# A change to a kernel

A Trainium2 kernel in raw Bass. Each change is traced through the code before it is run; then its result is given, and at the end why.

## The inputs

From the reference program:

~~~python
D_MODEL = 1024
BATCH = 1
SEQ = 256
DEPTH = 2
HEAD_DIM = 64
BRANCH_WIDTH = D_MODEL
N_BRANCH = 3
SSM_INNER = BRANCH_WIDTH
SSM_HEAD_DIM = 64
SSM_HEADS = SSM_INNER // SSM_HEAD_DIM
SSM_GROUPS = 4
SSM_HEADS_PER_GROUP = SSM_HEADS // SSM_GROUPS
SSM_STATE = 128
SSM_CONV_DIM = SSM_INNER + 2 * SSM_GROUPS * SSM_STATE
CONV_WIDTH = 4
SSD_CHUNK = 128
SWA_HEADS = BRANCH_WIDTH // HEAD_DIM
SWA_KV_HEADS = 4
SWA_GROUP = SWA_HEADS // SWA_KV_HEADS
SWA_WINDOW = 128
SWA_BLOCK = 128
FOX_HEADS = BRANCH_WIDTH // HEAD_DIM
FOX_BLOCK = 128
ROPE_THETA = 10000.0
NORM_EPS = 1e-6
IN_SIZES = (SSM_CONV_DIM, SSM_INNER, SSM_HEADS,
            SWA_HEADS * HEAD_DIM, SWA_KV_HEADS * HEAD_DIM, SWA_KV_HEADS * HEAD_DIM, BRANCH_WIDTH,
            FOX_HEADS * HEAD_DIM, FOX_HEADS * HEAD_DIM, FOX_HEADS * HEAD_DIM, FOX_HEADS, BRANCH_WIDTH,
            N_BRANCH * D_MODEL)
N_IN = sum(IN_SIZES)
DEPTH_2 = 1
MEM_LEN = 256
SSM_WIDTH = 512
SSM_GROUP = 16
SSM_STATE_2 = 64
def setup_inputs(seed=0):
    out = dict(first_inputs(seed))
    for name, value in second_inputs(seed + 1).items():
        if name != "x":
            out[name + "_2"] = value
    return out
def setup_inputs(seed=0):
    import zlib
    import numpy as np
    out = dict(_drawn_inputs(seed))
    spreads = {}
    factors = {'sinks': 3.731,
     'g_mem_2': 8.0,
     'lam_re_2': 64.0,
     'log_dt_2': 173.504,
     'c_im_2': 28.816,
     'g_q_2': 26.126,
     'g_k_2': 35.378,
     'g_qm_2': 6.594,
     'g_km_2': 7.961,
     'b_group_2': 52.976,
     'b_expert_2': 36.951,
     'lam_im_2': 8.0,
     'b_re_2': 8.0,
     'b_im_2': 8.0,
     'c_re_2': 8.0,
     'w_glu_2': 4.385,
     'g_ffn_2': 6.909}
    for name, (base, spread) in spreads.items():
        noise = np.random.default_rng([zlib.crc32(name.encode()), seed]).standard_normal(out[name].shape)
        drawn = base * np.exp(spread * noise) if base else spread * noise
        out[name] = __import__('jax').numpy.asarray(drawn.astype(out[name].dtype))
    for name, factor in factors.items():
        out[name] = (out[name] * factor).astype(out[name].dtype)
    return out
~~~

## The kernel

This version passes the check below. Parts that the changes do not touch are left out, as marked.

~~~python
from contextlib import ExitStack
from dataclasses import dataclass
import numpy as np
import concourse.bass as bass
from concourse import mybir
F32 = mybir.dt.float32
F32R = mybir.dt.float32r
BF16 = mybir.dt.bfloat16
I32 = mybir.dt.int32
ALU = mybir.AluOpType
ACT = mybir.ActivationFunctionType
AX = mybir.AxisListType.X
ADD, SUB, MUL, MAX, MIN = ALU.add, ALU.subtract, ALU.mult, ALU.max, ALU.min
P = 128
D = 1024
S = 256
T = S // P
KD = D // P
# ... lines 19 to 23 left out
LAYERS = 2
AHEAD = 3
PK = 2
CH = 512
# ... lines 28 to 33 stand in the diff
KVH = 4
# ... lines 35 to 41 left out
EXP, FF = 32, 512
NGRP, EPG = 4, 8
MORE = 3
# ... lines 45 to 48 left out
RING, LOOK = 8, 6
# ... lines 50 to 57 left out
UNITS = [(t, h) for t in range(T) for q in range(0, HEADS, 4) for h in (q, q + 1)]
# ... lines 59 to 69 left out
    for _ in main:
        pass
def run(steps):
    for _ in steps:
        pass
def idle(n):
    for _ in range(n):
# ... lines 77 to 82 left out
    def __call__(self, sem, by=1):
# ... lines 84 to 87 left out
        self.engine, self.sem, self.n = engine, sem, {}
        self.last = None
    def did(self, inst, sem=None, value=None):
        sem = self.sem if sem is None else sem
        if value is None:
            value = self.n.get(sem.name, 0) + 1
        self.n[sem.name] = value
        inst.then_inc(sem, 1)
        self.last = (sem, value)
    def prev(self):
        sem, value = self.last
        self.engine.wait_ge(sem, value)
class Banks:
    def __init__(self, slots):
        self.slots, self.at = slots, 0
# ... lines 103 to 117 left out
class Chunk:
    name: tuple
    lhs: tuple
    src: object
    n_k: int
    n: int
    out: str
    dst: object = None
    scale: object = None
    bias: object = None
    first: bool = False
# ... lines 129 to 134 stand in the diff
        starts = {}
        def sb(name, cols, dt=F32):
            starts[name] = -(-nc.sbuf_base // 32) * 32
            return ctx.enter_context(nc.sbuf_tensor(name, [P, cols], dt))
        def over_tile(name, cols, tile, skip=0, dt=F32R):
            return nc.alloc_sbuf_tensor_at(name, [P, cols], dt, offset=starts[tile] + 4 * skip)
        def sem(name):
            return ctx.enter_context(nc.semaphore(name))
        own_act, own_dve, own_pool = sem("act"), sem("dve"), sem("pool")
        in_consts, in_x, in_rows, in_mem, in_pos = (sem("in_" + n) for n in ("consts", "x", "rows", "mem", "pos"))
# ... lines 145 to 163 stand in the diff
        m_hi, m_lo, m_used = sem("m_hi_made"), sem("m_lo_made"), sem("m_used")
# ... lines 165 to 171 stand in the diff
        y_hi, y_lo = sb("y_hi", KD * S, F32R), sb("y_lo", KD * S, F32R)
        merged = sb("merged", T * D)
        R = [sb(f"r{i}", T * D) for i in range(11)]
# ... lines 175 to 181 stand in the diff
        maskbf = sb("masks_bf16", 3 * P, BF16)
# ... lines 183 to 186 left out
        ident, upto, ones_gt = consts[:, 0:128], consts[:, 128:256], consts[:, 256:512]
        ones, above = consts[:, 256:384], consts[:, 384:512]
        causal01 = consts[:, 128:256]
        causal_mask, window_mask = maskbf[:, 0:P], maskbf[:, P:3 * P]
        def tok(ap):
            return ap.rearrange("p (t c) -> p t c", t=T)
# ... lines 193 to 196 left out
        hT = tuple(by_k(a[:, :], KD) for a in (h_hi, h_lo))
        yT = tuple(by_k(a[:, :], KD) for a in (y_hi, y_lo))
        h_all, y_all = (by_k(over_tile(n + "_all", KD * S, n + "_hi", 0, F32)[:, :], KD) for n in ("h", "y"))
        at = [0]
# ... lines 201 to 211 stand in the diff
        es_b = stat(T * HEADS)
# ... lines 213 to 227 left out
        COLS1, COLS2 = d["cols_at"][0:2], d["cols_at"][2]
        ROWS1, ROWS2 = d["rows_at"][0:2], d["rows_at"][2]
        scaled_splits = [0]
        def split(tag, src, pair, n_k, ready=None, heads=None, col0=None, whole=False):
            scaled_splits[0] += col0 is not None and not whole
            return Split(tag, src, pair, n_k, ready, heads, col0, scaled_splits[0], whole)
        def cols_of(tag, w, c0, n, dst3, dcol, kind="plain", scale=None, lhs=hT, whole=False):
            got = []
            for o in range(0, n, CH):
                m = min(CH, n - o)
                got.append(Chunk((tag, o // CH), lhs, w[:, c0 + o:c0 + o + m], KD, m, kind,
                                 dst=lambda t, o=o, m=m: dst3[:, t, dcol + o:dcol + o + m], scale=scale, whole=whole))
            return got
        def mix_of(tag, y3, n_k, wg, wp, bias, first, lhs=None, **ready):
# ... lines 242 to 257 left out
        xbc = [tok(R[0][:, :]), tok(R[1][:, :])]
        za, kvb, qb, zb = tok(R[2][:, :]), tok(R[7][:, 0:D]), tok(R[6][:, :]), tok(R[8][:, :])
        cq, ck, cv, zc = (tok(R[i][:, :]) for i in range(4))
        y_a, y_b, y_c = (tok(R[i][:, :]) for i in (5, 8, 3))
# ... lines 262 to 272 left out
        q_rot = tok(R[9][:, :])
# ... lines 274 to 291 stand in the diff
                              gb[:, g0 + i * D:g0 + (i + 1) * D], i == 0, **ready)
# ... lines 293 to 310 left out
        def mix2(i, tag, y, wup, first=False, **ready):
            return mix_of((tag, 2), y, 4, w2[:, GATES2 + i * D:GATES2 + (i + 1) * D], d[wup], None, first, **ready)
        e2["memory"] = mix2(1, "dsa", y_dsa, "w_up_dsa", True, heads="dsa")
        e2["ssm"] = mix2(2, "mem", y_m, "w_up_mem", heads="mem")
# ... lines 315 to 333 stand in the diff
            return 8 if x == 0 else UNITS_OF if x < BLOCKS else 4
        def unit_halves(u):
            tiles = w_halves + [(y_hi, y_lo), (y_hi, y_lo), (h_hi, h_lo), (h_hi, h_lo)]
            hi, lo = tiles[u % RING]
# ... lines 338 to 345 left out
        ht = [tok(over_tile(f"ht_{n}", T * D, f"r{2 + i}")[:, :]) for i, n in enumerate(("hi", "lo"))]
        xt = [tuple(by_k(over_tile(f"xt_{n}{i}", KD * 2 * P, f"r{4 + 2 * i + j}")[:, :], KD) for j, n in enumerate(("hi", "lo"))) for i in range(2)]
# ... lines 348 to 363 left out
        row_i = bias_rows[1][:, 4:4 + 2 * PAIRS].bitcast(I32)
# ... lines 365 to 375 stand in the diff
        @block.tensor
        def tensor_program(e):
            nx = Awaited()
            bulk, work, mixed, ssm_banks = Banks([0, 1, 2, 3]), Banks([4, 5, 6]), Banks([7]), Banks([4, 5, 6, 7])
            n_piece, n_used, n_bias = [0], [0], [0]
            def take(ring, key):
                b = ring.turn()
                uses[b] += 1
                if uses[b] > 1:
                    e.wait_ge(drained[b], uses[b] - 1)
                acc[key] = (b, uses[b])
                return b, banks[b]
            def await_drained(key):
                b, n = acc[key]
                e.wait_ge(drained[b], n)
# ... lines 391 to 409 left out
            def product(out_, stat_pair, mov_pair, first, last, shared=False):
                (sh, sl), (mh, ml) = stat_pair, mov_pair
                e.matmul(out_, sh, mh, start=first, stop=False, skip_group_check=shared)
                e.matmul(out_, sh, ml, start=False, stop=False, skip_group_check=shared)
                return e.matmul(out_, sl, mh, start=False, stop=last, skip_group_check=shared)
            def next_piece():
                n = n_piece[0]
                n_piece[0] += 1
                e.wait_ge(w_lo, n + 1)
                return (n,) + halves(n)
# ... lines 420 to 428 left out
            def dense(chunks):
                for c in chunks:
                    if c.split is not None:
# ... lines 432 to 446 stand in the diff
                            for k in range(PK):
                                kk = k0 + k
                                if c.whole:
                                    done = e.matmul(bank[:, 0:c.n], c.lhs[0][:, kk, t * P:(t + 1) * P], hi[:, k, :], start=kk == 0, stop=kk == c.n_k - 1)
                                    continue
                                done = product(bank[:, 0:c.n], tuple(a[:, kk, t * P:(t + 1) * P] for a in c.lhs), (hi[:, k, :], lo[:, k, :]),
                                               kk == 0 and c.bias is None, kk == c.n_k - 1)
                            if ends:
                                done.then_inc(full[b], 1)
                        if ends:
                            used_at[n] = (full[got[1][0]], acc[(c.name, 1)][1])
                        else:
                            used(n, done)
                        yield
            def attention(tag, units, heads, dv, hs, keys_of, scores, v_of, p_buf, pT_buf):
                per_bank = min(CH // dv, heads)
                filled = {}
                for i in range(len(units) + 2):
# ... lines 465 to 480 left out
                    if i >= 2:
# ... lines 482 to 485 left out
                        for j in range(2):
# ... lines 487 to 498 left out
                            if filled[g] == per_bank:
                                done.then_inc(full[b], 1)
                    yield
            def mamba(l):
# ... lines 503 to 508 stand in the diff
                transposes(("b_tok", l), [bcT[:, g, 0:P] for g in range(GROUPS)])
                yield
                yield
                e.wait_ge(adt_ready, l + 1)
# ... lines 513 to 553 left out
            def window(l):
# ... lines 555 to 561 left out
                def scores(h, t, dst):
                    keys, par = (t + 1) * P, HD * (h % 2)
# ... lines 564 to 568 left out
                yield
# ... lines 570 to 593 stand in the diff
            def prepare():
                yield
                e.wait_ge(normed_made, nx(normed_made, T))
# ... lines 597 to 793 left out
        def vector_program(v):
# ... lines 795 to 797 left out
            def await_full(key):
                b, n = acc[key]
                v.wait_ge(full[b], n)
                return b, n, banks[b]
            def await_drained(key):
                b, n = acc[key]
                v.wait_ge(drained[b], n)
            def tt(out_, a, b, op, sem=None, value=None):
                o.did(v.tensor_tensor(out_, a, b, op), sem, value)
            def ts(out_, a, s1, s2, op0, op1=None, sem=None, value=None):
                o.did(v.tensor_scalar(out_, a, s1, s2, op0) if op1 is None else v.tensor_scalar(out_, a, s1, s2, op0, op1), sem, value)
            def stt(out_, a, s1, b, op0, op1, sem=None, value=None):
                o.did(v.scalar_tensor_tensor(out_, a, s1, b, op0, op1), sem, value)
# ... lines 811 to 833 left out
            def do_split(s):
# ... lines 835 to 847 left out
                for g in range(len(groups) + 1):
                    if g < len(groups):
                        k = groups[g][2]
                        b, n, bank = await_full(("split", s.tag, g))
                        if g >= 2:
                            v.wait_ge(split_made, 4 * s.order - 5 + g)
                        tt(by_k(scratch[2 + g % 2][:, 0:w * P], w), by_k(bank[:, 0:w * P], w), bc(small_cols[:, s.col0 + k:s.col0 + k + w], P), MUL, drained[b], n)
                    if g:
                        hi, lo = groups[g - 1][1]
# ... lines 857 to 863 stand in the diff
                        v.wait_ge(tanh_made, nx(tanh_made))
# ... lines 865 to 883 left out
            n_piece, n_fed = [0], [0]
# ... lines 885 to 890 left out
            def dense(chunks):
# ... lines 892 to 901 stand in the diff
                stt(r, x, -1.0, x, MUL, MAX, abs_made)
                v.wait_ge(exp_abs, nx(exp_abs))
# ... lines 904 to 920 left out
            def mamba(l):
                col = COLS1[l]
                for half in range(2):
# ... lines 924 to 939 left out
                    v.wait_ge(tanh_made, nx(tanh_made))
                    ts(R[3 + half][:, :], R[3 + half][:, :], 0.5, 0.5, MUL, ADD)
                    o.prev()
                    tt(R[half][:, :], R[half][:, :], R[3 + half][:, :], MUL, conv_ready)
# ... lines 944 to 950 stand in the diff
                stt(dt, dtr, 0.0, dt, MAX, ADD)
                o.prev()
                v.wait_ge(a_made, l + 1)
# ... lines 954 to 1020 left out
            def attention(tag, units, heads, dv, hs, keys_of, before, y3, stats_of, sink=None, gated=False):
                mx_all, sum_all = stats_of
                per_bank = min(CH // dv, heads)
                filled = {}
                for i in range(len(units) + 2):
                    if i < len(units):
                        t, h0 = units[i]
                        before(i, t, h0)
                        b, n, bank = await_full(("sc", tag, i))
                        c = t * heads + h0
                        mx = mx_all[:, c:c + hs + 1:hs]
                        o.did(v.tensor_reduce(mx, bank[:, 0:2 * keys_of(t)].rearrange("p (h k) -> p h k", h=2), AX, MAX))
                        o.prev()
                        if sink is not None:
                            tt(mx, mx, sink[:, h0:h0 + hs + 1:hs], MAX)
                            o.prev()
                        ts(mx, mx, -1.0, None, MUL, sem=max_made)
                    if i >= 2:
                        t, h0 = units[i - 2]
                        for j in range(2):
                            g = (t, (h0 + j * hs) // per_bank)
                            filled[g] = filled.get(g, 0) + 1
                            if filled[g] == per_bank:
                                first = g[1] * per_bank
                                finish(tag, g, t, first, i - 2, heads, dv, per_bank, y3, mx_all, sum_all, sink, gated)
                    yield
# ... lines 1047 to 1070 left out
            def window(l):
                await_drained(((("kv", l), 0), 1))
                for t in range(T):
# ... lines 1074 to 1076 left out
                    rope(k_dup[:, t, :, 0, :], kvb[:, t, 0:256].rearrange("p (g c) -> p g c", g=KVH), cosT[:, t, :], sinT[:, t, :],
# ... lines 1078 to 1107 stand in the diff
                o.prev()
# ... lines 1109 to 1461 left out
            def moe():
# ... lines 1463 to 1506 left out
                for t in range(T):
# ... lines 1508 to 1510 left out
                    o.prev()
# ... lines 1512 to 1522 stand in the diff
                weave(dense(L[l]["forget"]), forget(l), n_pieces(L[l]["forget"]), FORGET)
# ... lines 1524 to 1546 left out
        def scalar_program(a):
# ... lines 1548 to 1552 left out
            def await_full(key):
                b, n = acc[key]
                a.wait_ge(full[b], n)
                return b, banks[b]
            def await_drained(key):
                b, n = acc[key]
                a.wait_ge(drained[b], n)
# ... lines 1560 to 1580 left out
            def do_split(s):
# ... lines 1582 to 1587 left out
                for g, (hi, lo), k in groups_of(s):
                    if s.col0 is None:
                        b, bank = await_full(("split", s.tag, g))
                        a.copy(hi, by_k(bank[:, 0:w * P], w)).then_inc(half_made, 1)
                    else:
# ... lines 1593 to 1598 stand in the diff
                        if c.scale is None:
                            a.copy(c.dst(t), bank[:, 0:c.n]).then_inc(drained[b], 1)
                        else:
                            a.mul(c.dst(t), bank[:, 0:c.n], c.scale).then_inc(drained[b], 1)
# ... lines 1603 to 1626 left out
            def dense(chunks):
# ... lines 1628 to 1637 stand in the diff
                b, bank = await_full(key)
                a.copy(dst, bank).then_inc(drained[b], 1)
            def copy_blocks(key, yT_, n_k):
                w = min(4, n_k)
                for g in range(T * n_k // w):
                    t, k = divmod(g * w, n_k)
                    b, bank = await_full(key + (g,))
                    a.copy(yT_[:, k:k + w, t * P:(t + 1) * P], by_k(bank[:, 0:w * P], w)).then_inc(drained[b], 1)
            def exp_of_abs(r):
                a.wait_ge(abs_made, nx(abs_made))
                a.activation(r, r, ACT.Exp, scale=-1.0).then_inc(exp_abs, 1)
# ... lines 1649 to 1654 stand in the diff
                    yield
# ... lines 1656 to 1715 left out
            def window(l):
# ... lines 1717 to 1722 left out
                yield from attention(("b", l), UNITS, HEADS, HD, 2, lambda t: (t + 1) * P, p_4, pT_4, att["b"], sink=True)
# ... lines 1724 to 1729 stand in the diff
                yield from attention(("c", l), UNITS, HEADS, HD, 2, lambda t: (t + 1) * P, p_4, pT_4, att["c"])
                yield
            def sin_cos(sn, cs, x, tmp):
                a.wait_ge(angle_made, nx(angle_made))
# ... lines 1734 to 1841 left out
            a.wait_ge(in_consts, 32)
            a.wait_ge(in_x, 32)
            for l in range(LAYERS):
                if l:
# ... lines 1846 to 1851 stand in the diff
                weave(dense(L[l]["forget"]), forget(l), n_pieces(L[l]["forget"]), FORGET)
# ... lines 1853 to 1870 left out
            moe()
        @block.gpsimd
        def pool_program(g):
            o = Own(g, own_pool)
            def scale_quarter(k):
                at_ = (R[9], R[7])[k % 2]
                c0, c1 = (at_[:, j * CH:(j + 1) * CH].rearrange("p (i c) -> p i c", i=4) for j in (2, 3))
                tmc = R[8][:, D:2 * D].rearrange("p (a i c) -> p a i c", a=2, i=4)
# ... lines 1879 to 1908 left out
            def moe():
                for t in range(T):
                    g.wait_ge(ht_hi_made, t + 1)
                    g.tensor_tensor(by_k(ht[1][:, t, :], KD), apart(normed3[:, t, :], KD), by_k(ht[0][:, t, :].bitcast(F32), KD), SUB).then_inc(ht_lo_made, 1)
                for x in range(BLOCKS - 1):
                    store_rows(x)
                store_rows(BLOCKS - 1)
            run(ssm())
            moe()
        @block.sync
        def sync_program(s):
            n_piece, n_fed, n_bias = [0], [0], [0]
            def feed(upto):
                while n_fed[0] <= min(upto, len(pieces) - 1):
                    n = n_fed[0]
                    n_fed[0] += 1
                    if n >= 6 + n_halved:
# ... lines 1926 to 1932 stand in the diff
                        slot = n_bias[0] % 2
# ... lines 1934 to 1941 stand in the diff
            def load_rows(l):
# ... lines 1943 to 1945 left out
                r0 = ROWS1[l]
# ... lines 1947 to 1961 left out
            def ssm():
# ... lines 1963 to 1967 left out
                for k in range(4):
# ... lines 1969 to 1974 left out
                    if k == 1:
                        s.wait_ge(states_ready, 2)
# ... lines 1977 to 1989 stand in the diff
                    weave(dense(L[l]["last"]), prepare(), n_pieces(L[l]["last"]), PREPARE)
            r0 = ROWS2["small"]
            n_small = 64 * 2 + 128 * 2 + NGRP + EXP
            s.dma_start(rows2[:, :], d["rows"][:, r0:r0 + n_small].to_broadcast([P, n_small])).then_inc(in_rows2, 16)
# ... lines 1994 to 2032 left out
                s.dma_start(out[t * P:(t + 1) * P, :], x3[:, t, :]).then_inc(stored, 16)
# ... lines 2034 to 2040 stand in the diff
# ... lines 2041 to 2051 left out
    c[:, 1056:1064] = np.arange(8, 0, -1)
# ... lines 2053 to 2058 stand in the diff
    from concourse.bass_utils import run_bass_kernel_spmd as run
# ... lines 2060 to 2062 left out
    cols, at = [], []
# ... lines 2064 to 2075 left out
    rows, rat = [], []
    def addr(v):
        r0 = sum(len(x) for x in rows)
# ... lines 2079 to 2098 left out
    arrays = {"x": a["x"][0], "w_in": a["w_in"], "w_proj": a["w_proj"], "w_out": a["w_out"],
              "consts": shape_constants(), "cols": np.concatenate(cols, 1), "rows": np.concatenate(rows)[None, :],
# ... lines 2101 to 2106 stand in the diff
        arrays[n] = a[n + "_2"][0]
    feed, d = {}, {}
    for n, v in arrays.items():
        v = np.ascontiguousarray(v)
# ... lines 2111 to 2116 stand in the diff
    r = run(nc, [feed], core_ids=[0])
    return r.results[0]["out_x"].reshape(1, S, D)
~~~

## The check

Each version is built for the chip and then run in the instruction-level simulator with its race detector on. The run must end, and the outputs must be finite and agree with the reference within bounds. A version can fail by a data race, a semaphore race, a deadlock, NaN or inf, wrong values, a read of memory that it has not written, or a refusal by the build. The simulator fills memory that was never written with NaN and refuses most reads of bytes that still belong to an earlier tile.

## Change 1, to the kernel above

~~~diff
--- before.py
+++ after.py
@@ -28,6 +28,7 @@
 EPS = 1e-6
 NEG = -1e30
 XBC, ZA, DT, KV, ZB = 0, 2048, 3072, 4112, 4624
+NARROW = 32
 QB, CQ, CK, CV, CF, CZ, GATES = 3088, 5648, 6672, 7696, 8720, 8736, 9760
 N_IN = GATES + 3 * D
 HEADS, HD = 16, 64
@@ -129,6 +130,7 @@
     split: object = None
     needs: object = None
     whole: bool = False
+    pk: int = PK
 def build(nc, d, out):
     ctx = ExitStack()
     with ctx:
@@ -145,19 +147,20 @@
         in_rows2, in_final, in_glu, in_router, stored = (sem(n) for n in ("in_rows2", "in_final", "in_glu", "in_router", "stored"))
         in_raw = [sem(f"in_raw{i}") for i in range(6)]
         in_bias = [sem(f"in_bias{i}") for i in range(2)]
+        in_gates, gates_stored = sem("in_gate_bias"), sem("gate_bias_stored")
         in_quarter = [sem(f"in_quarter{i}") for i in range(2)]
         w_hi, w_lo, w_used, bias_used = sem("w_hi_made"), sem("w_lo_made"), sem("w_used"), sem("bias_used")
         full = [sem(f"full{i}") for i in range(8)]
         drained = [sem(f"drained{i}") for i in range(8)]
-        squares_summed, rs_guess, tanh_made, half_made, exp_abs, a_made, sink_exp, ya_squared, exp_soft, trig_made, dt5_made, rad_made, gelu_tanh, glu_tanh, gate_silu = (
-            sem(n) for n in ("squares_summed", "rs_guess", "tanh_made", "half_made", "exp_abs", "a_made", "sink_exp", "ya_squared", "exp_soft",
+        squares_summed, rs_guess, tanh_made, half_made, gates_hi, cum_made, exp_abs, a_made, sink_exp, ya_squared, exp_soft, trig_made, dt5_made, rad_made, gelu_tanh, glu_tanh, gate_silu = (
+            sem(n) for n in ("squares_summed", "rs_guess", "tanh_made", "half_made", "gates_hi_made", "cum_made", "exp_abs", "a_made", "sink_exp", "ya_squared", "exp_soft",
                              "trig_made", "dt5_made", "rad_made", "gelu_tanh", "glu_tanh", "gate_silu"))
         var_made, abs_made, max_made, sink_sum, conv_made, ya_made, soft_in, angle_made, rad_in, gelu_in, scaled_made = (
             sem(n) for n in ("var_made", "abs_made", "max_made", "sink_sum", "conv_made", "ya_made", "soft_in", "angle_made", "rad_in", "gelu_in", "scaled_made"))
-        masks_made, normed_made, split_made, conv_ready, adt_ready, xds_ready, lhs_ready, m_ready = (
-            sem(n) for n in ("masks_made", "normed_made", "split_made", "conv_ready", "adt_ready", "xds_ready", "lhs_ready", "m_ready"))
-        y_a_ready, rope_ready, bias_mat, merged_ready, rot_ready, sel_ready, y_dsa_done, heads_ready, v_ready, states_ready, gelu_ready, y_ssm_done = (
-            sem(n) for n in ("y_a_ready", "rope_ready", "bias_mat", "merged_ready", "rot_ready", "sel_ready", "y_dsa_done", "heads_ready",
+        masks_made, gates_lo, normed_made, split_made, conv_ready, adt_ready, xds_ready, lhs_ready, m_ready = (
+            sem(n) for n in ("masks_made", "gates_lo_made", "normed_made", "split_made", "conv_ready", "adt_ready", "xds_ready", "lhs_ready", "m_ready"))
+        y_a_ready, rope_ready, lf_ready, merged_ready, rot_ready, sel_ready, y_dsa_done, heads_ready, v_ready, states_ready, gelu_ready, y_ssm_done = (
+            sem(n) for n in ("y_a_ready", "rope_ready", "lf_ready", "merged_ready", "rot_ready", "sel_ready", "y_dsa_done", "heads_ready",
                              "v_ready", "states_ready", "gelu_ready", "y_ssm_done"))
         quarter_scaled, quarter_used, x_final = sem("quarter_scaled"), sem("quarter_used"), sem("x_final")
         in_moe = [sem(f"in_moe{i}") for i in range(6)]
@@ -165,7 +168,7 @@
         in_gain, ht_hi_made, ht_lo_made, mask_ready, slots_ready = (sem(n) for n in ("in_gain", "ht_hi_made", "ht_lo_made", "mask_ready", "slots_ready"))
         more_ready, hid_hi_made = (sem(n) for n in ("more_ready", "hid_hi_made"))
         scattered, in_y = ([sem(f"{n}{i}") for i in range(2)] for n in ("scattered", "in_y"))
-        consts = sb("consts", 1408)
+        consts = sb("consts", 1280)
         small_cols = sb("small_cols", d["cols"].shape[1])
         x_t = sb("x", T * D)
         h_hi, h_lo = sb("h_hi", KD * S, F32R), sb("h_lo", KD * S, F32R)
@@ -175,7 +178,8 @@
         w_raw = sb("w_raw", 6 * PK * CH)
         w_halves = [(sb(f"w_hi{i}", PK * CH, F32R), sb(f"w_lo{i}", PK * CH, F32R)) for i in range(4)]
         bias_rows = [sb(f"bias{i}", CH) for i in range(2)]
-        small = sb("small", 1792)
+        small = sb("small", 1856)
+        picks = sb("picks", 17, F32R)
         rows = sb("rows", 80)
         scratch = [sb(f"scratch{i}", CH) for i in range(4)]
         idbf = sb("ident_bf16", P, BF16)
@@ -201,11 +205,15 @@
         def stat(n):
             a = small[:, at[0]:at[0] + n]
             at[0] += n
-            if at[0] > 1792:
+            if at[0] > 1856:
                 raise ValueError("statistics area is full")
             return a
         nrm = (stat(2 * T), stat(T), stat(T), stat(T))
-        dtr, fr_, dt, adt, z_a, q_a, lf, z_f, q_f = (tok(stat(32)) for _ in range(9))
+        dt, adt, z_a, q_a, z_f, q_f = (tok(stat(32)) for _ in range(6))
+        lf2 = tok(stat(T * 64))
+        lf = lf2[:, :, 0:16]
+        narrow = tok(stat(T * NARROW))
+        dtr, fr_ = narrow[:, :, 0:16], narrow[:, :, 16:32]
         na, decs = stat(16), stat(32)
         ss8, r8, tmp8 = stat(8), stat(8), stat(8)
         att = {n: (stat(T * h), stat(T * h)) for n, h in (("b", HEADS), ("c", HEADS), ("dsa", 8), ("mem", 4))}
@@ -274,18 +282,23 @@
         k_dup = R[7][:, D:2 * D].rearrange("p (t g u c) -> p t g u c", t=T, g=KVH, u=2)
         k_flat = tok(R[7][:, D:2 * D])
         qT, kT_b, kT_c = by_k(R[6][:, :], KD), by_k(R[10][:, 0:D], KVH), by_k(R[7][:, :], KD)
-        lf_mats = [R[10][:, 3 * i * P:3 * (i + 1) * P] for i in range(4)]
+        cum = over_tile("cum", S, "r10", D)[0:64, :]
         mem3, memT = tok(R[7][:, :]), by_k(R[5][:, :], KD)
+        G = 3 * D // P
+        gates_raw = merged[:, 0:LAYERS * G]
+        gates_half = [over_tile(f"gates_{n}", LAYERS * G, "merged", (i + 1) * P)[:, :] for i, n in enumerate(("hi", "lo"))]
+        bias_halves = [over_tile(f"bias_halves{i}", CH, f"bias{i}")[0:2, :] for i in range(2)]
         L = []
         for l in range(LAYERS):
-            w, wp, gb, g0, c = d["w_in"][l], d["w_proj"][l], d["rows"], ROWS1[l] + 80, COLS1[l]
+            w, wp, gb, g0, c = d["w_in"][l], d["w_proj"][l], d["gate_rows"], l * 3 * D, COLS1[l]
             e = {}
             e["h"] = split(("h", l), normed, hT, KD, col0=c["norm"])
-            e["first"] = cols_of(("dt", l), w, DT, 16, dtr, 0) + cols_of(("xbc0", l), w, XBC, D, xbc[0], 0)
+            thin = Chunk(("narrow", l), hT, d["w_narrow"][l], KD, NARROW, "turned", dst=scratch[0][0:NARROW, 0:S], pk=KD)
+            e["first"] = [thin] + cols_of(("xbc0", l), w, XBC, D, xbc[0], 0)
             e["mamba"] = (cols_of(("xbc1", l), w, XBC + D, D, xbc[1], 0) + cols_of(("za", l), w, ZA, D, za, 0, "silu")
                           + cols_of(("qb", l), w, QB, D, qb, 0, scale=HD ** -0.5) + cols_of(("kv", l), w, KV, CH, kvb, 0)
                           + cols_of(("zb", l), w, ZB, D, zb, 0, "silu"))
-            e["window"] = (cols_of(("cf", l), w, CF, 16, fr_, 0) + cols_of(("cq", l), w, CQ, D, cq, 0, scale=HD ** -0.5)
+            e["window"] = (cols_of(("cq", l), w, CQ, D, cq, 0, scale=HD ** -0.5)
                            + cols_of(("ck", l), w, CK, D, ck, 0) + cols_of(("cv", l), w, CV, D, cv, 0) + cols_of(("zc", l), w, CZ, D, zc, 0, "silu"))
             def mix(i, tag, y, **ready):
                 return mix_of((tag, l), y, KD, w[:, GATES + i * D:GATES + (i + 1) * D], wp[i],
@@ -315,19 +328,22 @@
         e2["last"] = mix2(0, "ssm", None, "w_up_ssm", lhs=(ysT,)) + out_of("out2", d["w_out_2"], (merged_ready, 8 * LAYERS + 8), whole=True)
         e2["ffn"] = split("ffn", normed3, (h_all,), KD, whole=True)
         pieces = []
-        def add_pieces(src, n_k, n):
-            for k0 in range(0, n_k, PK):
-                pieces.append((src[k0 * P:(k0 + PK) * P, :], n))
+        def add_pieces(c):
+            if c.pk == KD:
+                pieces.append((c.src.rearrange("p (k n) -> p k n", k=KD), c.n, KD))
+                return
+            for k0 in range(0, c.n_k, PK):
+                pieces.append((c.src[k0 * P:(k0 + PK) * P, :].rearrange("(k p) n -> p k n", p=P), c.n, PK))
         def n_pieces(chunks):
-            return sum(c.n_k // PK for c in chunks)
+            return sum(c.n_k // c.pk for c in chunks)
         for l in range(LAYERS):
             for stage in ("first", "mamba", "window", "forget", "last"):
                 for c in L[l][stage]:
-                    add_pieces(c.src, c.n_k, c.n)
+                    add_pieces(c)
         n_halved = len(pieces)
         for stage in ("kmv", "q", "sparse", "memory", "ssm", "last"):
             for c in e2[stage]:
-                add_pieces(c.src, c.n_k, c.n)
+                add_pieces(c)
         def first_unit(x):
             return 0 if x == 0 else UNITS_OF * x - 4
         def units_in(x):
@@ -365,11 +381,12 @@
         unit_row, token_row, index_row = consts[:, 1088:1216], consts[:, 1216:1218], consts[:, 1218:1250]
         def halves(n):
             hi, lo = w_halves[n % 4]
-            cols = pieces[n][1]
-            return tuple(a[:, 0:PK * cols].rearrange("p (k n) -> p k n", k=PK) for a in (hi, lo))
+            _, cols, k = pieces[n]
+            return tuple(a[:, 0:k * cols].rearrange("p (k n) -> p k n", k=k) for a in (hi, lo))
         def raw_of(n):
             c = (n % 6) * PK * CH
-            return w_raw[:, c:c + PK * pieces[n][1]].rearrange("p (k n) -> p k n", k=PK)
+            _, cols, k = pieces[n]
+            return w_raw[:, c:c + k * cols].rearrange("p (k n) -> p k n", k=k)
         acc, used_at, last_pv = {}, {}, {}
         uses = [0] * 8
         block = ctx.enter_context(nc.Block())
@@ -432,15 +449,24 @@
                         do_split(c.split)
                     if c.needs is not None:
                         await_split(c.needs)
+                    if c.out == "turned":
+                        b, bank = take(bulk, (c.name, 0))
+                        n, hi, lo = next_piece()
+                        for k in range(KD):
+                            done = product(bank[0:c.n, 0:S], (hi[:, k, :], lo[:, k, :]), tuple(a[:, k, :] for a in c.lhs), k == 0, k == KD - 1)
+                        done.then_inc(full[b], 1)
+                        used_at[n] = (full[b], acc[(c.name, 0)][1])
+                        yield
+                        continue
                     got = [take(bulk, (c.name, t)) for t in range(T)]
                     if c.bias is not None:
                         slot = n_bias[0] % 2
                         n_bias[0] += 1
                         e.wait_ge(in_bias[slot], 16 * ((n_bias[0] + 1) // 2))
                         for b, bank in got:
-                            done = e.matmul(bank[:, 0:c.n], ones[0:1, :], bias_rows[slot][0:1, 0:c.n], start=True, stop=False)
+                            done = e.matmul(bank[:, 0:c.n], picks[0:2, 16:17].to_broadcast([2, P]), bias_halves[slot][:, 0:c.n], start=True, stop=False)
                         done.then_inc(bias_used, 1)
-                    for k0 in range(0, c.n_k, PK):
+                    for k0 in range(0, c.n_k, c.pk):
                         n, hi, lo = (whole_piece if c.whole else next_piece)()
                         ends = k0 + PK == c.n_k
                         for t, (b, bank) in enumerate(got):
@@ -503,6 +529,12 @@
                 for half in range(2):
                     await_drained((((f"xbc{half}", l), 1), 1))
                     transposes(("raw", l, half), blocks_of(xbc[half], KD))
+                    if half == 0:
+                        await_drained((("narrow", l), 0))
+                        b, bank = take(work, ("thin", l))
+                        for t in range(T):
+                            done = e.transpose(bank[:, t * NARROW:(t + 1) * NARROW], scratch[0][0:NARROW, t * P:(t + 1) * P], ident[0:NARROW, 0:NARROW])
+                        done.then_inc(full[b], 1)
                     yield from idle(5)
                 e.wait_ge(conv_ready, 2 * l + 2)
                 transposes(("x_tok", l), [xT[:, k, t * P:(t + 1) * P] for t in range(T) for k in range(KD)])
@@ -570,24 +602,22 @@
             def forget(l):
                 await_drained(((("cq", l), 1), 1))
                 transposes(("qTc", l), blocks_of(cq, KD))
+                e.wait_ge(lf_ready, l + 1)
+                b, bank = take(work, ("cum", l))
+                e.matmul(bank[0:64, 0:P], lf2[:, 0, :], upto, start=True, stop=True)
+                e.matmul(bank[0:64, P:S], lf2[:, 0, :], ones, start=True, stop=False)
+                e.matmul(bank[0:64, P:S], lf2[:, 1, :], upto, start=False, stop=True).then_inc(full[b], 1)
                 yield
                 await_drained(((("ck", l), 1), 1))
                 transposes(("kTc", l), blocks_of(ck, KD))
                 yield
                 await_drained(("kTc", l, 3))
+                await_drained(("cum", l))
                 def scores(h, t, dst):
                     keys, par = (t + 1) * P, HD * (h % 2)
                     e.matmul(dst, qT[par:par + HD, h // 2, t * P:(t + 1) * P], kT_c[par:par + HD, h // 2, 0:keys], start=True, stop=False)
-                    bm = lf_mats[mats[0] % 4]
-                    mats[0] += 1
-                    e.wait_ge(bias_mat, nx(bias_mat))
-                    if t == 0:
-                        e.matmul(dst, upto, bm[:, 0:P], start=False, stop=False)
-                        return e.matmul(dst, idbf[:, :], causal_mask, start=False, stop=True)
-                    e.matmul(dst, upto, bm[:, P:3 * P], start=False, stop=False)
-                    e.matmul(dst[:, 0:P], ones, bm[:, 0:P], start=False, stop=False)
-                    return e.matmul(dst[:, P:2 * P], idbf[:, :], causal_mask, start=False, stop=True)
-                mats = [0]
+                    e.matmul(dst, picks[0:64, h:h + 1].to_broadcast([64, P]), cum[:, 0:keys], start=False, stop=False)
+                    return e.matmul(dst[:, t * P:(t + 1) * P], idbf[:, :], causal_mask, start=False, stop=True)
                 yield from attention(("c", l), UNITS, HEADS, HD, 2, lambda t: (t + 1) * P, scores, lambda h, b: cv[:, b, h * HD:(h + 1) * HD],
                                      [R[4][:, 0:CH], R[4][:, CH:2 * CH]], [R[4][:, 2 * CH:3 * CH], R[4][:, 3 * CH:4 * CH]])
                 yield
@@ -857,7 +887,7 @@
                         v.wait_ge(half_made, nx(half_made))
                         tt(lo, by_k(scratch[2 + (g - 1) % 2][:, 0:w * P], w), hi.bitcast(F32), SUB, split_made)
             def evict(c):
-                for t in range(T):
+                for t in range(T if c.out != "turned" else 0):
                     if c.out == "silu":
                         e_t = scratch[n_silu[0] % 2]
                         n_silu[0] += 1
@@ -892,10 +922,10 @@
                 for c in chunks:
                     if c.split is not None:
                         do_split(c.split)
-                    for k0 in range(0, c.n_k, PK):
+                    for k0 in range(0, c.n_k, c.pk):
                         feed(n_piece[0] + AHEAD)
                         n_piece[0] += 1
-                        if k0 + PK == c.n_k:
+                        if k0 + c.pk == c.n_k:
                             evict(c)
                         yield
             def log1p_exp_neg_abs(r, x, z, q):
@@ -944,7 +974,7 @@
                     yield
                 yield
                 v.wait_ge(in_rows, 16 * (l + 1))
-                await_drained(((("dt", l), 0), 1))
+                await_drained(("thin", l))
                 tt(dtr, dtr, dt_bias.unsqueeze(1).to_broadcast([P, T, 16]), ADD)
                 o.prev()
                 log1p_exp_neg_abs(dt, dtr, z_a, q_a)
@@ -1078,30 +1108,25 @@
                          KVH, R[10][:, 0:256].rearrange("p (h c) -> p h c", h=KVH))
                     o.did(v.tensor_copy(k_dup[:, t, :, 1, :], k_dup[:, t, :, 0, :]), rope_ready)
                     yield
-                await_drained(((("cf", l), 0), 1))
                 tt(fr_, fr_, f_bias.unsqueeze(1).to_broadcast([P, T, 16]), ADD)
                 o.prev()
                 log1p_exp_neg_abs(lf, fr_, z_f, q_f)
                 stt(lf, fr_, 0.0, lf, MIN, SUB)
+                o.prev()
+                o.did(v.tensor_copy(lf2[:, :, 32:48], lf), lf_ready)
                 yield
                 yield
                 await_drained(((("zb", l), 1), 1))
                 yield from attention(("b", l), UNITS, HEADS, HD, 2, lambda t: (t + 1) * P, lambda i, t, h0: None, y_b, att["b"], sink=sinks, gated=True)
                 yield
             def forget(l):
-                yield
-                yield
-                def mats(i, t, h0):
-                    for j in range(2):
-                        h = h0 + 2 * j
-                        bm = lf_mats[(2 * i + j) % 4]
-                        if t == 0:
-                            ts(bm[:, 0:P], above, lf[:, 0, h:h + 1], None, MUL, sem=bias_mat)
-                        else:
-                            ts(bm[:, 0:P], above, lf[:, 0, h:h + 1], None, MUL)
-                            ts(bm[:, P:3 * P], ones_gt, lf[:, 1, h:h + 1], None, MUL, sem=bias_mat)
+                v.wait_ge(cum_made, l + 1)
+                b, n, bank = await_full(("cum", l))
+                stt(cum[32:64, :], bank[32:64, 0:S], -1.0, cum[32:64, :].bitcast(F32), MUL, SUB, drained[b], n)
+                yield
+                yield
                 await_drained(((("zc", l), 1), 1))
-                yield from attention(("c", l), UNITS, HEADS, HD, 2, lambda t: (t + 1) * P, mats, y_c, att["c"], gated=True)
+                yield from attention(("c", l), UNITS, HEADS, HD, 2, lambda t: (t + 1) * P, lambda i, t, h0: None, y_c, att["c"], gated=True)
                 yield
             def sin_cos(x, n, tmp):
                 ts(n, x, TURNS, ROUND, MUL, ADD)
@@ -1512,11 +1537,16 @@
                     stt(x3[:, t, :], yt[:, 1, :], top2[:, t:t + 1], x3[:, t, :], MUL, ADD, x_final)
             v.wait_ge(in_consts, 32)
             o.did(v.tensor_copy(maskbf[:, 0:3 * P], consts[:, 512:896]))
+            o.did(v.tensor_copy(picks[:, :], consts[:, 1250:1267]))
+            o.did(v.memset(lf2, 0.0))
             o.did(v.tensor_copy(idbf[:, :], ident), masks_made)
             v.wait_ge(in_x, 32)
             for l in range(LAYERS):
                 normalize(x3, normed)
                 do_split(L[l]["h"])
+                if l == 0:
+                    v.wait_ge(gates_hi, 1)
+                    tt(gates_half[1], gates_raw, gates_half[0].bitcast(F32), SUB, gates_lo)
                 run(dense(L[l]["first"]))
                 weave(dense(L[l]["mamba"]), mamba(l), n_pieces(L[l]["mamba"]), MAMBA)
                 weave(dense(L[l]["window"]), window(l), n_pieces(L[l]["window"]), WINDOW)
@@ -1593,6 +1623,12 @@
                         await_drained(("split", s.tag, g))
                         a.copy(hi, by_k(scratch[2 + g % 2][:, 0:w * P], w)).then_inc(half_made, 1)
             def evict(c):
+                if c.out == "turned":
+                    for key in silus[-2:]:
+                        await_drained(key)
+                    b, bank = await_full((c.name, 0))
+                    a.copy(c.dst, bank[0:c.n, 0:S]).then_inc(drained[b], 1)
+                    return
                 for t in range(T):
                     if c.out == "plain":
                         b, bank = await_full((c.name, t))
@@ -1628,10 +1664,10 @@
                 for c in chunks:
                     if c.split is not None:
                         do_split(c.split)
-                    for k0 in range(0, c.n_k, PK):
+                    for k0 in range(0, c.n_k, c.pk):
                         feed(n_piece[0] + AHEAD)
                         n_piece[0] += 1
-                        if k0 + PK == c.n_k:
+                        if k0 + c.pk == c.n_k:
                             evict(c)
                         yield
             def copy_out(key, dst):
@@ -1649,6 +1685,9 @@
             def mamba(l):
                 for half in range(2):
                     copy_blocks(("raw", l, half), raw_c[half], KD)
+                    if half == 0:
+                        b, bank = await_full(("thin", l))
+                        a.copy(narrow, tok(bank[:, 0:T * NARROW])).then_inc(drained[b], 1)
                     yield from idle(4)
                     a.wait_ge(conv_made, nx(conv_made))
                     a.activation(R[3 + half][:, :], R[half][:, :], ACT.Tanh, scale=0.5).then_inc(tanh_made, 1)
@@ -1724,6 +1763,8 @@
                 yield
             def forget(l):
                 copy_blocks(("qTc", l), qT, KD)
+                b, bank = await_full(("cum", l))
+                a.mul(cum, bank[0:64, 0:S], -1.0).then_inc(cum_made, 1)
                 yield
                 copy_blocks(("kTc", l), kT_c, KD)
                 yield
@@ -1846,6 +1887,9 @@
                     await_drained(((("out", l - 1), 1), 1))
                 rms_factor(x3, normed)
                 do_split(L[l]["h"])
+                if l == 0:
+                    a.wait_ge(in_gates, 16 * LAYERS)
+                    a.copy(gates_half[0], gates_raw).then_inc(gates_hi, 1)
                 run(dense(L[l]["first"]))
                 weave(dense(L[l]["mamba"]), mamba(l), n_pieces(L[l]["mamba"]), MAMBA)
                 weave(dense(L[l]["window"]), window(l), n_pieces(L[l]["window"]), WINDOW)
@@ -1926,7 +1970,7 @@
                         s.wait_ge(*used_at[n - 6])
                     elif n >= 6:
                         s.wait_ge(w_lo, n - 5)
-                    s.dma_start(raw_of(n), pieces[n][0].rearrange("(k p) n -> p k n", p=P)).then_inc(in_raw[n % 6], 16)
+                    s.dma_start(raw_of(n), pieces[n][0]).then_inc(in_raw[n % 6], 16)
             def dense(chunks):
                 for c in chunks:
                     if c.bias is not None:
@@ -1934,8 +1978,8 @@
                         if n_bias[0] >= 2:
                             s.wait_ge(bias_used, n_bias[0] - 1)
                         n_bias[0] += 1
-                        s.dma_start(bias_rows[slot][0:1, 0:c.n], c.bias).then_inc(in_bias[slot], 16)
-                    for k0 in range(0, c.n_k, PK):
+                        s.dma_start(bias_halves[slot][:, 0:c.n], c.bias).then_inc(in_bias[slot], 16)
+                    for k0 in range(0, c.n_k, c.pk):
                         feed(n_piece[0] + AHEAD + 2)
                         n_piece[0] += 1
                         yield
@@ -1977,13 +2021,25 @@
                         s.dma_start(R[0][:, :].rearrange("p (k n) -> p k n", k=4), d["w_glu"].rearrange("(k p) n -> p k n", p=P)).then_inc(in_glu, 16)
                 yield
                 yield
-            s.dma_start(consts[:, 0:1408], d["consts"]).then_inc(in_consts, 16)
+            s.dma_start(consts[:, 0:1280], d["consts"]).then_inc(in_consts, 16)
             s.dma_start(small_cols[:, :], d["cols"]).then_inc(in_consts, 16)
             for t in range(T):
                 s.dma_start(x_t[:, t * D:(t + 1) * D], d["x"][t * P:(t + 1) * P, :]).then_inc(in_x, 16)
             for l in range(LAYERS):
                 load_rows(l)
-                run(dense(L[l]["first"] + L[l]["mamba"] + L[l]["window"] + L[l]["forget"]))
+                if l == 0:
+                    for m in range(LAYERS):
+                        s.dma_start(gates_raw[:, m * G:(m + 1) * G], d["rows"][:, ROWS1[m] + 80:ROWS1[m] + 80 + 3 * D].rearrange("a (p g) -> p (a g)", p=P)).then_inc(in_gates, 16)
+                run(dense(L[l]["first"]))
+                if l == 0:
+                    s.wait_ge(gates_lo, 1)
+                    for i in range(2):
+                        for m in range(LAYERS):
+                            s.dma_start(d["gate_rows"][i:i + 1, m * 3 * D:(m + 1) * 3 * D].rearrange("a (p g) -> p (a g)", p=P), gates_half[i][:, m * G:(m + 1) * G]).then_inc(gates_stored, 16)
+                run(dense(L[l]["mamba"] + L[l]["window"]))
+                if l == 0:
+                    s.wait_ge(gates_stored, 32 * LAYERS)
+                run(dense(L[l]["forget"]))
                 if l < LAYERS - 1:
                     run(dense(L[l]["last"]))
                 else:
@@ -2034,7 +2090,7 @@
             s.wait_ge(stored, 16 * T)
 def shape_constants():
     i = np.arange(P)
-    c = np.zeros((P, 1408), np.float32)
+    c = np.zeros((P, 1280), np.float32)
     c[:, 0:128] = np.eye(P)
     c[:, 128:256] = i[:, None] <= i[None, :]
     c[:, 256:384] = 1.0
@@ -2053,6 +2109,8 @@
     c[:, 1088:1216] = np.arange(1, P + 1)
     c[:, 1216:1218] = 2 * (i[:, None] + P * np.arange(T)) + 1
     c[:, 1218:1250] = np.arange(EXP)
+    c[0:64, 1250:1266] = i[0:64, None] % 32 == np.arange(16)
+    c[:, 1266] = 1.0
     return c
 def kernel(**inputs):
     import concourse.bacc as bacc
@@ -2101,6 +2159,8 @@
               "b_re": b_pad["re"], "b_im": b_pad["im"], "c_re": c_pad["re"], "c_im": c_pad["im"],
               "mem": a["mem_2"][0], "pos": a["positions_2"],
               "pos_col": a["positions_2"].reshape(T, P).T}
+    thin = np.concatenate([a["w_in"][:, :, c:c + 16] for c in (DT, CF)], 2)
+    arrays["w_narrow"] = thin.reshape(LAYERS, KD, P, NARROW).transpose(0, 2, 1, 3).reshape(LAYERS, P, KD * NARROW)
     for n in ("w_in", "w_out"):
         arrays[n + "_2"] = a[n + "_2"][0]
     for n in ("w_mem_kv", "w_glu", "w_up_ssm", "w_up_dsa", "w_up_mem", "w_group", "w_expert", "w_gate", "w_up", "w_down"):
@@ -2111,6 +2171,7 @@
         feed["in_" + n] = v
         d[n] = nc.dram_tensor("in_" + n, v.shape, mybir.dt.from_np(v.dtype), kind="ExternalInput").ap()
     d["cols_at"], d["rows_at"] = at, rat
+    d["gate_rows"] = nc.dram_tensor("gate_rows", (2, LAYERS * 3 * D), F32R, kind="Internal").ap()
     d["y_rows"] = nc.dram_tensor("y_rows", (2 * S, D), F32, kind="Internal").ap()
     out = nc.dram_tensor("out_x", (S, D), F32, kind="ExternalOutput").ap()
     build(nc, d, out)
~~~

### Trace

1. Hunks in order.
 - `NARROW = 32`; `Chunk.pk`.
 - Semaphores `in_gates`, `gates_stored`, `gates_hi`, `cum_made`, `gates_lo` added; `bias_mat` becomes `lf_ready`.
 - `consts` 1408 to 1280, `small` 1792 to 1856, new `picks` (17, F32R).
 - Stats: `lf2` [P,2,64], `narrow` [P,2,32], with `dtr` and `fr_` views of it.
 - `lf_mats` become `cum` at r10 column 1024; gate halves over `merged`; `bias_halves` over `bias{i}`.
 - The dt and cf chunks become one "turned" chunk; pieces carry their k count.
 - PE: turned product, K=2 bias, thin transposes, cumulative matmuls, new scores.
 - DVE: low half of `cum`, `lf2` copy, `picks`, gate low halves. ACT: turned evict, `narrow`, `cum`, gate high halves.
 - SP: gate load, store to `gate_rows`, reload as bias. Host: constants, `w_narrow`, `gate_rows`.

2. Space. `consts` frees 512 bytes per partition; `small` adds 256 and `picks` 68, 96 when padded to 32. The net is a fall of 160 bytes. Stats grow from 9·32=288 to 6·32+128+64=384, so 96 more against 64 of new limit. That needs 32 columns of earlier slack, and the remaining `stat` calls are partly left out, so the sum cannot be formed. The highest printed constant slice ends at 1250 and the new ones at 1267, inside 1280.

3. Narrow weights. `w_narrow` goes (2,1024,32) to (2,8,128,32) to (2,128,8,32) to (2,128,256), so `"p (k n) -> p k n"` gives row k·128+p at [p,k]. A piece is 8·32=256 columns, inside PK·CH=1024. On all four engines `range(0, 8, 8)` runs once, and `n_pieces` gives 8//8=1. PE calls `next_piece()` once. `ends = k0 + PK == c.n_k` still uses PK, but the turned branch continues before it and all other chunks have pk=2.

4. Turned product. Stationary [128,32], moving [128,256], output `bank[0:32, 0:256]`, 1 KiB in one bank. The first matmul has k=0 start, the last k=7 stop. One bank is taken, one `full` increment made, and ACT drains it once. DVE's loop runs zero times, so nothing drains it twice.

5. Does ACT's write to `scratch[0]` meet a silu reader? The evict awaits the drain of `silus[-2:]`, covering both scratch slots. In layer 0 the list is empty. In the other direction, PE transposes read `scratch[0]` before the next silu write: ACT waits for `full` of ("thin", l) in the first step of `mamba`, before the `za` evicts, which follow eight xbc1 pieces, provided the weave starts that step earlier. The MAMBA value is left out.

6. Thin. Two transposes [32,128] to [128,32] fill columns 0:64 of one work bank; `ident[0:32,0:32]` matches. ACT copies them as `p (t c)` to `narrow`. DVE waits `await_drained(("thin", l))` before `dtr`, and `fr_` is used later on the same queue. PE awaits the narrow drain, which ACT issues in the earlier `first` stage, so no cycle forms.

7. Gate bias. Each layer loads 3072 values as 128×24, so `gates_raw` is 48 columns; the halves start at columns 128 and 256. ACT waits 16·2=32, which is both DMAs in full. DVE waits `gates_hi`, and SP waits `gates_lo` before four stores. These total 64, equal to `32 * LAYERS`. Bias loads come only in `forget` and `last`, after that wait. The Trainium skill's DMA page asks for the full completion count before a dependent DMA, and this wait supplies it. Would `merged` be overwritten before the stores have read it? Bias DMA, `in_bias`, PE, `full` and DVE form a chain behind `gates_stored`, if the biased gate chunk comes first in the mix; `mix_of` is left out.

8. Bias product. `picks[0:2, 16:17]` is ones; K=2 adds high and low rows. All operands are F32R, source and destination of the DMA included. `picks` is copied before the DVE instruction raising `masks_made`; the Trainium skill's tensor page states that VectorE is strict FIFO. PE's wait on that semaphore is in left-out lines.

9. Cumulative sum. `lf2` is zeroed once; `lf` fills 0:16 and, after `o.prev()`, 32:48. With `upto[s,j] = s<=j`, `bank[0:64,0:128]` holds prefix sums of t=0. For t=1 a `ones` product of t=0 is added. Does the second `start=True` ruin the first region? It clears bits, not data, and the first group is finished; the third matmul adds onto columns whose bits are set.

10. Halves of `cum`. ACT writes −sum rounded to F32R and raises `cum_made`; DVE waits it and `full`, then computes −sum − high for partitions 32:64. Only one input is in PSUM, and both start at partition 32. ACT's read has ended, so the bank is not shared. `drained[b]` rises once, and PE awaits it before scores. Column 1024 of r10 lies beyond `kT_b` (0:1024) and the rope scratch (also within 0:1024). Other r10 users in left-out lines cannot be judged.

11. Values of the scores. The old term was sum over key to query; the new is −cum(key), differing by a constant per query row, which softmax removes; there is no sink in c. For h=0 rows 0 and 32 are picked, for h=15 rows 15 and 47. For t=0 keys=128, for t=1 256; the causal mask lands on the last block and block 0 needs none.

12. Row tiles. For odd h, `par`=64: the q·k product uses rows 64:128, then `cum` uses rows 0:64 into the same `dst`. The old follower had K=128. Can the two K=64 products overlap? The skill's PSUM page says writes from different row tiles of one tiling mode into one bank × quadrant collide on silicon. At (t=0,h=1) nothing but queue order lies between them. Unit pairing h, h+2 keeps earlier products at one parity; this new product does not. It is a real hardware exposure. Whether the check's detector models two writes on the one TensorE queue this way is not settled by the printed lines; the skill also says matmuls start and complete in program order.

13. Deadlock in `forget`. PE waits `lf_ready` l+1, raised in DVE's `window`; ACT copies qTc and then cum, matching PE's bank takes; DVE waits only for those. No engine waits backwards.

14. Weighing. Counts, layouts and arithmetic agree throughout. The riskiest new access is the row-0 `cum` product behind a row-64 product in one bank; PE order and `await_drained(("cum", l))` close the data order but not the tile overlap. A bank conflict is the leading alternative, with stat-area overflow next. The forecast leans narrowly to a pass.

Verdict before the run: it passes the check (chance of passing: 60 in 100).

### Result

The version was refused by the build.

~~~text
ValueError: only gpsimd can initiate dmas that cast (dtypes that differ, or float32r to float32r), but attempted to cast in_=AP(tensor=SBTensorHandle(name='gates_hi_52', shape=VecI64([128, 48]), dtype=dt.float32r, base_partition=0, manual_sbuf_range=(48832, 49024), manual_base_name='gates_hi', donated_from=None), offset=0, ap=[[48, 128], [1, 24]], const_val=None, runtime_checks=(), dep_tracking_offset=None) to out=AP(tensor=DRamTensorHandle(name='gate_rows', shape=VecI64([2, 6144]), dtype=dt.float32r, base_partition=0, manual_sbuf_range=None, manual_base_name=None, donated_from=None), offset=0, ap=[[24, 128], [1, 24]], const_val=None, runtime_checks=(), dep_tracking_offset=None)
  line 2177, in kernel: build(nc, d, out)
  line 1962, in build: @block.sync
  line 2038, in sync_program: s.dma_start(d["gate_rows"][i:i + 1, m * 3 * D:(m + 1) * 3 * D].rearrange("a (p g) -> p (a g)", p=P), gates_half[i][:, m * G:(m + 1) * G]).then_inc(gates_stored, 16)
~~~

## Trying a fix

The build refuses a DMA issued on `s` whose two ends are both float32r: `gates_hi`, shape [128, 48], into `gate_rows`, shape [2, 6144]. Its rule counts float32r to float32r as a cast, and only gpsimd may start one. The change set this off by declaring `gate_rows` as `F32R` and storing `gates_half[i]` from the sync queue. The bias reload into `bias_halves[slot]` has the same slip, hidden because the build stops at the store. Step 8 of the trace noted the types but not the rule. The store only has to move bytes, so a `F32` tensor in DRAM and a `bitcast(F32)` source suffice. The reload feeds a float32r matmul, so its destination stays float32r and it moves to the gpsimd queue, ahead of `run(ssm())`, in PE's chunk order, keeping the `gates_stored` and `bias_used` waits.

~~~diff
--- before.py
+++ after.py
@@ -1958,4 +1958,15 @@
                     store_rows(x)
                 store_rows(BLOCKS - 1)
+            g.wait_ge(gates_stored, 32 * LAYERS)
+            n_bias = 0
+            for l in range(LAYERS):
+                for stage in ("first", "mamba", "window", "forget", "last"):
+                    for c in L[l][stage]:
+                        if c.bias is not None:
+                            slot = n_bias % 2
+                            if n_bias >= 2:
+                                g.wait_ge(bias_used, n_bias - 1)
+                            n_bias += 1
+                            g.dma_start(bias_halves[slot][:, 0:c.n], c.bias).then_inc(in_bias[slot], 16)
             run(ssm())
             moe()
@@ -1974,10 +1985,4 @@
             def dense(chunks):
                 for c in chunks:
-                    if c.bias is not None:
-                        slot = n_bias[0] % 2
-                        if n_bias[0] >= 2:
-                            s.wait_ge(bias_used, n_bias[0] - 1)
-                        n_bias[0] += 1
-                        s.dma_start(bias_halves[slot][:, 0:c.n], c.bias).then_inc(in_bias[slot], 16)
                     for k0 in range(0, c.n_k, c.pk):
                         feed(n_piece[0] + AHEAD + 2)
@@ -2036,9 +2041,6 @@
                     for i in range(2):
                         for m in range(LAYERS):
-                            s.dma_start(d["gate_rows"][i:i + 1, m * 3 * D:(m + 1) * 3 * D].rearrange("a (p g) -> p (a g)", p=P), gates_half[i][:, m * G:(m + 1) * G]).then_inc(gates_stored, 16)
-                run(dense(L[l]["mamba"] + L[l]["window"]))
-                if l == 0:
-                    s.wait_ge(gates_stored, 32 * LAYERS)
-                run(dense(L[l]["forget"]))
+                            s.dma_start(d["gate_rows"][i:i + 1, m * 3 * D:(m + 1) * 3 * D].rearrange("a (p g) -> p (a g)", p=P), gates_half[i][:, m * G:(m + 1) * G].bitcast(F32)).then_inc(gates_stored, 16)
+                run(dense(L[l]["mamba"] + L[l]["window"] + L[l]["forget"]))
                 if l < LAYERS - 1:
                     run(dense(L[l]["last"]))
@@ -2172,5 +2174,5 @@
         d[n] = nc.dram_tensor("in_" + n, v.shape, mybir.dt.from_np(v.dtype), kind="ExternalInput").ap()
     d["cols_at"], d["rows_at"] = at, rat
-    d["gate_rows"] = nc.dram_tensor("gate_rows", (2, LAYERS * 3 * D), F32R, kind="Internal").ap()
+    d["gate_rows"] = nc.dram_tensor("gate_rows", (2, LAYERS * 3 * D), F32, kind="Internal").ap()
     d["y_rows"] = nc.dram_tensor("y_rows", (2 * S, D), F32, kind="Internal").ap()
     out = nc.dram_tensor("out_x", (S, D), F32, kind="ExternalOutput").ap()
~~~

For the gate biases the sync queue then moves only float32, and the one casting load is on gpsimd. The values are already rounded, so the cast should keep them. Counts on `in_bias` and `bias_used` stay as before, and the load still follows all four stores. The new risk is that Pool reaches `ssm()` only after the last gate bias; likely nothing in the layers needs it earlier. Faults hidden so far, such as the row-tile overlap of step 12, weigh more. Chance of passing: 70 in 100.

The patched version failed with a data race.

~~~text
PsumBankConflict: PSUM bank conflict (core 0): PE WRITE(bank5) and the earlier PE WRITE(bank5) both use PSUM bank 5, partitions 0-31, and nothing orders them: the earlier instruction is PE instruction #1392 and engine PE is only synchronized with PE instructions through #1349. PSUM collision: two Tensor Engine matmuls from different row tiles (stationary operands at SBUF partitions 64 and 0, tiling mode 64x128) write the same PSUM bank quadrant (partitions 0-127 and 0-127) without ordering. The PE array runs different row tiles of one tiling mode concurrently; on trn2 this is NRT error 1004 (PSUM_COLLISION) at 4 or more fp32 columns per matmul and silently wrong sums at 1-2 columns. Order the two with a semaphore wait, or put them on different banks. (neuron-cc's scheduler fences such pairs, in a pass concourse does not run; Tile serializes the accesses to each PSUM bank.)
[cut]
~~~

### A second try, on top of the first

The first fault is gone: the version now builds, and another fault that the refusal hid shows. It is the one step 12 named. On bank 5, matmuls with stationary operands at SBUF partitions 64 and 0, both in tiling mode 64x128, have no order beyond PE instruction #1349, and the earlier is #1392. In `scores`, an odd `h` gives `par` = 64 for the q·k product; the change's `picks[0:64, h:h + 1]` product then writes the same `dst` from partition 0. The old follower spanned 128 rows. The message is cut after its advice. The `cum` product has to span all rows again. `picks` is already zero in rows 64 to 127 of columns 0:16, so only `cum` needs finite rows there. DVE can zero them each layer before the instruction that raises `drained[b]`, which PE awaits.

~~~diff
--- before.py
+++ after.py
@@ -283,5 +283,6 @@
         k_flat = tok(R[7][:, D:2 * D])
         qT, kT_b, kT_c = by_k(R[6][:, :], KD), by_k(R[10][:, 0:D], KVH), by_k(R[7][:, :], KD)
-        cum = over_tile("cum", S, "r10", D)[0:64, :]
+        cum_all = over_tile("cum", S, "r10", D)[:, :]
+        cum = cum_all[0:64, :]
         mem3, memT = tok(R[7][:, :]), by_k(R[5][:, :], KD)
         G = 3 * D // P
@@ -617,5 +618,5 @@
                     keys, par = (t + 1) * P, HD * (h % 2)
                     e.matmul(dst, qT[par:par + HD, h // 2, t * P:(t + 1) * P], kT_c[par:par + HD, h // 2, 0:keys], start=True, stop=False)
-                    e.matmul(dst, picks[0:64, h:h + 1].to_broadcast([64, P]), cum[:, 0:keys], start=False, stop=False)
+                    e.matmul(dst, picks[:, h:h + 1].to_broadcast([P, P]), cum_all[:, 0:keys], start=False, stop=False)
                     return e.matmul(dst[:, t * P:(t + 1) * P], idbf[:, :], causal_mask, start=False, stop=True)
                 yield from attention(("c", l), UNITS, HEADS, HD, 2, lambda t: (t + 1) * P, scores, lambda h, b: cv[:, b, h * HD:(h + 1) * HD],
@@ -1123,4 +1124,5 @@
                 v.wait_ge(cum_made, l + 1)
                 b, n, bank = await_full(("cum", l))
+                ts(cum_all[64:128, :], consts[64:128, 0:S], 0.0, None, MUL)
                 stt(cum[32:64, :], bank[32:64, 0:S], -1.0, cum[32:64, :].bitcast(F32), MUL, SUB, drained[b], n)
                 yield
~~~

The product again uses a 128-row stationary operand, the shape that followed the q·k product in the passing kernel. Its added rows multiply zero by zero, so the sums stay as they were. The zeroing runs on the in-order DVE queue ahead of the `drained[b]` increment. The risks are another user of r10 columns 1024 to 1279 in a left-out line, and a later fault, such as accuracy or the overlays on `merged`, that this conflict hid. Chance of passing: 77 in 100.

The patched version passed the check.

The run confirms the two patches together: the casting reload belongs on gpsimd, and a 128-row `cum` product ends the bank conflict. The second patch cures the fault; the patched version was not run on a chip. It adds one zeroing of `cum_all[64:128, :]` per layer. "has to span all rows again" is too strong: the message also allows a semaphore wait or different banks. That `ssm()` may start late rests on left-out lines.

## Why change 1 failed

The builder's rule decides the first fault: only gpsimd may start a DMA that casts. The Trainium skill's DMA page agrees: cast during DMA is SWDGE only, and a float32r source is read as float32, so a float32r destination always casts. Before the change the bias load went from `d["rows"]` to F32 `bias_rows` and did not cast.

The second rule is that two products from different row tiles of one tiling mode may not write one bank and quadrant with queue order alone between them. The old bias product took its stationary operand, `upto`, from all 128 partitions. The change's product used rows 0 to 63 right behind one on rows 64 to 127.

On a chip. The build refuses this version, so no program exists and nothing reaches a chip.

The trace in hindsight. Step 8 states the dtypes correctly: "All operands are F32R, source and destination of the DMA included." It does not ask which engine may issue such a DMA, though on the sync queue that pairing is exactly what is refused. Step 7 counted the four stores and their semaphores, 64 in all, without asking whether the sync queue may issue them. The `F32R` in `nc.dram_tensor("gate_rows", ...)`, the default of `over_tile`, the prefix `s.dma_start` and the DMA page's cast row would have shown it before the run. Step 7 also cites the completion-count rule rightly, but it bears only on order.

Step 12 was right, and the run after the first try answered its open question: the check's detector does object to two unordered writes on the one TensorE queue when they come from different row tiles of one tiling mode and use one bank and quadrant. The patched version keeps the `cum` product on all 128 rows and passed. Step 14 called this access the riskiest and a bank conflict the leading alternative, yet leaned to a pass. The refused DMA was not among its risks, and the stat-area overflow that it listed did not occur. Step 3 has a slip that decides nothing: `range(0, 8, 8)` runs once on three engines, not four, since PE's turned branch continues before that loop.

To carry over. When a change adds a DMA that touches a float32r tensor, read both dtypes and the issuing engine together: a float32r destination counts as a cast even from a float32r source, and only gpsimd may issue it. When it shortens the rows of a matmul that shares a bank with another, compare their row tiles too: queue order does not separate two row tiles of one tiling mode.
